# A change to a kernel

A Trainium2 kernel in raw Bass. Each change is traced through the code before it is run; then its result is given, and at the end why.

## The inputs

From the reference program:

~~~python
D_MODEL = 1024
BATCH = 1
SEQ = 512
DEPTH = 2
DEC_BATCH = 8
DEC_SEQ = 8
PAST_LEN = 2048
PAGE_SIZE = 128
HEAD_DIM = 64
N_HEADS = D_MODEL // HEAD_DIM
H_A = N_HEADS // 2
KVH_A = 2
G_A = H_A // KVH_A
H_B = N_HEADS - H_A
CMP_LEN = 32
CMP_STRIDE = 16
CMP_HIDDEN = 2 * HEAD_DIM
SEL_LEN = 64
SEL_TOP = 16
WIN_A = 512
DIL_CONFIGS = ((128, 1), (512, 4), (2048, 16))
WIN_B = 2048
D_FF = 4 * D_MODEL
BLOCK = 128
RMS_EPS = 1e-6
NEG = -1e30
FORCE = 1e9
SCALE = HEAD_DIM ** -0.5
SPLITS = (H_A * HEAD_DIM, 2 * KVH_A * HEAD_DIM, 2 * KVH_A * HEAD_DIM, 2 * KVH_A * HEAD_DIM,
          3 * H_A, H_B * HEAD_DIM, 2 * H_B * HEAD_DIM)
D_IN = sum(SPLITS)
kernel_name = 'nsa_dilated_hybrid_decode'
_drawn_inputs = setup_inputs
def setup_inputs(seed: int = 0) -> dict:
    key = jax.random.key(seed)
    ks = jax.random.split(key, 20)
    n_pages = PAST_LEN // PAGE_SIZE
    n_used = DEC_BATCH * n_pages
    n_pool = -(-(n_used * 5) // 4)
    nrm = jax.random.normal
    f32 = jnp.float32
    page_table = jax.random.permutation(ks[0], n_pool)[:n_used].reshape(DEC_BATCH, n_pages).astype(jnp.int32)
    return {
        'x_prompt': nrm(ks[1], (BATCH, SEQ, D_MODEL), f32),
        'x_sample': nrm(ks[2], (DEC_BATCH, DEC_SEQ, D_MODEL), f32),
        'cache_kv_cmp': nrm(ks[3], (DEPTH, n_pool, PAGE_SIZE, 2, KVH_A, HEAD_DIM), f32),
        'cache_kv_sel': nrm(ks[4], (DEPTH, n_pool, PAGE_SIZE, 2, KVH_A, HEAD_DIM), f32),
        'state_kv_win': nrm(ks[5], (DEPTH, DEC_BATCH, min(WIN_A, PAST_LEN), 2, KVH_A, HEAD_DIM), f32),
        'state_kv_dil': nrm(ks[6], (DEPTH, DEC_BATCH, min(WIN_B, PAST_LEN), 2, H_B, HEAD_DIM), f32),
        'page_table': page_table,
        'norm_attn': 1.0 + 0.02 * nrm(ks[7], (DEPTH, D_MODEL), f32),
        'w_in': nrm(ks[8], (DEPTH, D_MODEL, D_IN), f32) * D_MODEL ** -0.5,
        'cmp_pe': 0.1 * nrm(ks[9], (DEPTH, 2, CMP_LEN, HEAD_DIM), f32),
        'cmp_w1': nrm(ks[10], (DEPTH, 2, CMP_LEN, HEAD_DIM, CMP_HIDDEN), f32) * (CMP_LEN * HEAD_DIM) ** -0.5,
        'cmp_w2': nrm(ks[11], (DEPTH, 2, CMP_HIDDEN, HEAD_DIM), f32) * CMP_HIDDEN ** -0.5,
        'w_out': nrm(ks[12], (DEPTH, D_MODEL, D_MODEL), f32) * D_MODEL ** -0.5,
        'norm_mlp': 1.0 + 0.02 * nrm(ks[13], (DEPTH, D_MODEL), f32),
        'w_up': nrm(ks[14], (DEPTH, D_MODEL, D_FF), f32) * D_MODEL ** -0.5,
        'w_down': nrm(ks[15], (DEPTH, D_FF, D_MODEL), f32) * D_FF ** -0.5,
        'norm_final': 1.0 + 0.02 * nrm(ks[16], (D_MODEL,), f32),
    }
def setup_inputs(seed=0):
    import zlib
    import numpy as np
    out = dict(_drawn_inputs(seed))
    spreads = {}
    factors = {}
    for name, (base, spread) in spreads.items():
        noise = np.random.default_rng([zlib.crc32(name.encode()), seed]).standard_normal(out[name].shape)
        drawn = base * np.exp(spread * noise) if base else spread * noise
        out[name] = __import__('jax').numpy.asarray(drawn.astype(out[name].dtype))
    for name, factor in factors.items():
        out[name] = (out[name] * factor).astype(out[name].dtype)
    return out
~~~

## The kernel

This version passes the check below. Parts that the changes do not touch are left out, as marked.

~~~python
from contextlib import ExitStack
import concourse.bass as bass
import numpy as np
from concourse import mybir
F32 = mybir.dt.float32
I32 = mybir.dt.int32
ALU = mybir.AluOpType
ACT = mybir.ActivationFunctionType
X = mybir.AxisListType.X
ds = bass.ds
P = 128
D = 1024
KT = D // P
DEPTH = 2
SEQ = 512
NB, NS = 8, 8
ROWS_S = NB * NS
PAST = 2048
PAGE = 128
NPG = PAST // PAGE
POOL = 160
HD = 64
NT = 5
# ... lines 24 to 30 left out
WIN = 512
# ... lines 32 to 40 left out
NZ = len(Z_CHUNKS) * NT
NZT = 5 * NT
FIRST = ("ident", "mhalf", "all_ones")
STG = 4
# ... lines 45 to 49 left out
NU = len(UNITS)
U_UP, U_END = 4, NU
WS, SS = 4, 3
STEPS_A, STEPS_D = 8, 4
STEPS, ROUNDS = STEPS_A + STEPS_D, 4
AHEAD, TO_T, TO_PV = 4, 3, 4
STEPS_L = ROUNDS * STEPS
TD_PTC, TD_SD, TD_PTW, TD_PTD, TD_PTS, TD_N = 0, 1, 2, 3, 4, 6
TD_BANK = {TD_PTC: 1, TD_SD: 0, TD_PTW: 1, TD_PTD: 0, TD_PTS: 1, TD_PTS + 1: 0}
SC_KTC, SC_S, SC_NEW, SC_WIN, SC_VC, SC_IMP, SC_SEL, SC_LEAST, SC_SUM, SC_OUT, SC_N = 0, 1, 2, 3, 4, 5, 6, 8, 9, 10, 11
# ... lines 60 to 66 stand in the diff
K_NEAR = NEAR + NS
AT_NEAR, AT_FAR = P, P + K_NEAR
KEYS_D = AT_FAR + FAR
KA, KB = 4 * P + 16 * K_NEAR, 16 * FAR
BATCH_ROWS, at_ = {}, 0
for piece_, n_ in (("dilated_k", P * (KA + 2 * KB)), ("dilated_v_last", P * CH), ("dilated_v", NEAR * (ND_TILES - 1) * CH),
# ... lines 73 to 141 left out
        self.sem, self.per, self.unit = ctx.enter_context(nc.semaphore(name)), per, unit
    def at(self, i, k):
        return i * (self.per * self.unit) + (k * self.unit + 1)
def build(nc, i, o):
    ctx = ExitStack()
    with ctx:
        def sb(name, *shape, dt=F32):
            return ctx.enter_context(nc.sbuf_tensor(name, list(shape), dt))
        def load_sem(name, per):
            return Count(ctx, nc, name, per, 16)
        def ev(name, per):
            return Count(ctx, nc, name, per)
        const = {n: sb("c_" + n, *a.shape) for n, a in constants().items() if n in FIRST}
        packed, at = sb("constants", *shape_constants()["constants"].shape), 0
# ... lines 156 to 158 left out
                at += a.shape[1]
        ident, slopes = const["ident"], const["slopes"]
# ... lines 161 to 169 stand in the diff
        ncbias = sb("ncbias", P, 2)
        gate = sb("gate", P, NT, 24)
        sgate = sb("sgate", P, NB, 3)
        ktcp = sb("ktcp", P, 2, NCK_P)
        vcp = sb("vcp", 2 * NCK_P, 128)
        qd = sb("qd", P, NB, 64)
        qdb = sb("qdb", P, 4, NB, NS, 2)
# ... lines 177 to 186 left out
        zone = sb("zone", P, 21900)
        def part(at, *shape, rows=slice(0, P)):
            n = int(np.prod(shape))
            v = zone[rows, at:at + n]
            if len(shape) == 1:
                return v
            names = "abcd"[:len(shape)]
            return v.rearrange(f"p ({' '.join(names)}) -> p {' '.join(names)}",
                               **dict(zip(names[1:], shape[1:])))
# ... lines 196 to 199 left out
        W = 11328
# ... lines 201 to 203 left out
        stg_at = W + 8100
# ... lines 205 to 219 left out
        he, hid = part(m, 256), part(m + 256, 2, 256)
        ktc, vc = part(m + 768, 128), part(m + 896, 128)
        s_c = part(m + 1024, 128, rows=slice(0, 64))
        ptc = part(m + 1152, 64)
        s_win = part(m + 1216, 576, rows=high)
        s_d = part(m + 2048, KEYS_D)
        d_own = part(m + 1792, 512)
        o_own = part(m + 2496, 2, P)
# ... lines 228 to 233 stand in the diff
        uT = [part(9216, KT, TOK), part(13824, KT, TOK)]
        m1_sb, m16_sb, m167_sb = part(18432, 2, HALF), part(19008, 2, HALF), part(19584, 2, HALF)
        c22_sb, c21_sb, c12_sb = part(20160, 2, HALF), part(20736, 2, HALF), part(21312, 2, HALF)
        n_at = (9216, 13824)
        xsq, xsum = [part(a, 2, 2, TOK) for a in n_at], [part(a + 4 * TOK, TOK) for a in n_at]
        scales = part(n_at[1] + 5 * TOK, NT, P)
# ... lines 240 to 246 stand in the diff
        x_ld = [load_sem(f"rows_loaded{t}", 0) for t in range(NT)]
        gain_ld, comp_ld = load_sem("gains_loaded", 0), load_sem("compression_loaded", 3)
# ... lines 249 to 251 left out
        x_tr, x_put, x_h = ev("rows_transposed", 2 * NT), ev("rows_kept", 2 * NT), ev("rows_gained", 2 * NT)
        sq, sq_pair, sq_add = ev("squares", 8), ev("squares_paired", 3), ev("squares_added", 4)
        n_sum, n_eps, n_pow = ev("norm_sums", 1), ev("norm_means", 1), ev("norm_powers", 1)
        n_rec, n_diag, n_scale = ev("norm_inverses", 1), ev("norm_diagonals", 1), ev("norm_scales", 2)
        h_rdy, w_gain = ev("gained", 16), ev("weights_gained", 16)
        z_mm = ev("z_products", NZ)
        z_stg = ev("z_staged", NZ)
        z_tr = ev("z_transposed", NZT)
        z_te = ev("z_transposed_kept", NZT)
        z_v = ev("z_values_kept", 3 * NT - 1)
        g_exp = ev("gates_exp", NT)
# ... lines 263 to 268 left out
        z_out = [load_sem(f"z_stored{s}", slot_n[s]) for s in range(STG)]
# ... lines 270 to 275 left out
        hid_p, hexp_p, hdone_p = ev("prompt_hidden", 2), ev("prompt_hidden_exp", 2), ev("prompt_hidden_done", 2)
        kvc_p, kvc_pk = ev("prompt_compressed", 2), ev("prompt_compressed_kept", 2)
        a_s, a_sb, a_e = ev("scores", STEPS_L), ev("scores_biased", 2 * STEPS_L), ev("probs", 2 * STEPS_L)
        a_w, a_n = ev("row_weights", STEPS_L), ev("probs_weighted", 2 * STEPS_L)
        a_t, a_o = ev("probs_transposed", 2 * STEPS_L), ev("outputs", STEPS_L)
        a_pt = ev("first_head_kept", STEPS_L), ev("second_head_kept", STEPS_L)
        c_s, c_b, c_e, c_w, c_n, c_t, c_k = (ev("chunk_" + n, ROUNDS) for n in (
            "scores", "scores_biased", "probs", "row_weights", "probs_weighted", "probs_transposed", "probsT_kept"))
        a_bias = ev("head_bias", 8)
        a_q, a_g = ev("pair_copies", 12), ev("pair_gates", ROUNDS)
        s_q, s_clear = ev("batch_queries", 1), ev("query_strips_cleared", 1)
        og_a, og_d = ev("sparse_pair_kept", ROUNDS), ev("dilated_pair_kept", ROUNDS)
        sel_ld, win_ld = load_sem("selected_loaded", NPG), load_sem("window_loaded", 1)
        kda_ld, kdb_ld = load_sem("dilated_ka_loaded", 2), load_sem("dilated_kb_loaded", 1)
        vd_ld = load_sem("dilated_v_loaded", 4)
# ... lines 291 to 296 stand in the diff
        s_bm = ev("selection_bias", 1)
        s_mask = ev("selection_mask", 1)
        s_gs = ev("group_sums_scaled", 1)
        s_least, s_pad = ev("half_max", 1), ev("selected_padded", 1)
        d_scaled, o_scaled = ev("dilated_out_scaled", 1), ev("sparse_out_scaled", 2)
        oa_full, od_full = ev("sparse_out", 1), ev("dilated_out", 1)
        pts_act, ptk_act = ev("selected_probs_kept", 1), ev("probsT_of_batch_kept", 5)
        kv_act = ev("chunk_keys_values_kept", 2)
# ... lines 305 to 311 stand in the diff
        m1_kept, m_taken = ev("m1_kept", NU), ev("unit_banks_taken", 6 * NU)
        x_add, acc_add, r_mul = ev("residual_added", 12 + 32), ev("blocks_added", 24), ev("blocks_scaled", 32)
        th_rdy, td_rdy = ev("h_combined", 20), ev("u_combined", 16)
        u_relu, u_sq = ev("u_relu", 16), ev("u_squared", 16)
        tail = ev("last_weights_used", 1)
        y_tr, y_kept = ev("final_transposed", 2 * NT), [ev(f"final_kept{n}", NT) for n in range(2)]
        fin_out = [load_sem(f"final_stored{n}", 1) for n in range(2)]
        win_out = load_sem("window_state_stored", 0)
        waits_taken_sp, waits_taken_act, waits_taken_pool, waits_taken_pe, waits_taken_dve = (
            ctx.enter_context(nc.semaphore(f"waits_taken_{e}")) for e in ("sp", "act", "pool", "pe", "dve"))
# ... lines 322 to 333 stand in the diff
            for c in by_engine[name]:
                eng.sem_inc(c.sem, 1)
        block = ctx.enter_context(nc.Block())
        def z_kind(n):
            return Z_CHUNKS[n // NT][0], n % NT
# ... lines 339 to 343 left out
        def load_window(eng, l, b):
            eng.dma_start(kw_sb.rearrange("p g f -> p (g f)"), of_batch("window", l, b, P)).then_inc(win_ld.sem, 16)
# ... lines 346 to 475 left out
        def _(act):
# ... lines 477 to 511 left out
            def out_rows(n, l):
                kind, t = z_kind(n)
                R, L = ROWS[t], ds(l, 1)
# ... lines 515 to 545 left out
            def project(l):
                for n in range(NZ):
                    kind, t = z_kind(n)
                    R = ROWS[t]
# ... lines 550 to 583 left out
            def prompt_hidden_exp(l):
                for s in range(2):
# ... lines 586 to 588 left out
                    nc.scalar.activation(he[:, 0:2 * NCK_P], bank[2 + s][:, 0:2 * NCK_P], ACT.Exp,
                                         scale=-1.0, bias=ncbias[:, s:s + 1]).then_inc(hexp_p.sem, 1)
            def step_probs(l, g, m):
                n, w, slot = g * STEPS + m, step_keys(m), m % 4
                for k in range(2):
                    act.wait_ge(a_sb.sem, a_sb.at(l, 2 * n + k + 1))
                    at = 2 * slot + k
                    nc.scalar.activation(
                        p_sb[:, slot, k, 0:w], p_sb[:, slot, k, 0:w], ACT.Exp, scale=-1.0,
                        bias=stat[:, 16 + at:17 + at], accum_out=stat[:, 32 + at:33 + at]).then_inc(a_e.sem, 1)
            def keep_first_head(l, g, m):
# ... lines 600 to 603 left out
                copy(p_pt[m % 2][:, 0, 0:w], bank[4][:, 0:w]).then_inc(a_pt[0].sem, 1)
            def keep_pair(l, g, q, B, done):
# ... lines 606 to 613 stand in the diff
                        step_probs(l, *in_round(g, m))
                    if m == 6:
                        act.wait_ge(c_b.sem, c_b.at(l, g + 1))
                        nc.scalar.activation(p_c, p_c, ACT.Exp).then_inc(c_e.sem, 1)
                    if m == 9:
                        act.wait_ge(c_t.sem, c_t.at(l, g + 1))
                        copy(p_ptc, bank[7][low, :]).then_inc(c_k.sem, 1)
# ... lines 621 to 624 left out
            for t in range(NT):
                R = ROWS[t]
# ... lines 627 to 633 left out
            act.sem_inc(h_rdy.sem, 16)
            act.dma_start(packed[:], i["constants"]).then_inc(c_ld.sem, 16)
            act.dma_start(pages[0:1, :], i["page_table"].rearrange("(o b) g -> o (b g)", o=1)).then_inc(c_ld.sem, 16)
            with act.Fori(0, DEPTH) as l:
                project(l)
                prompt_steps(l, 0, 2, AHEAD, False)
# ... lines 640 to 653 stand in the diff
                        nc.scalar.activation(scores, scores, ACT.Exp, scale=-1.0, bias=stat[rows, 23 + n:24 + n],
                                             accum_out=stat[rows, 27 + n:28 + n]).then_inc(s_exp.sem, 1)
                    act.wait_ge(kda_used.sem, kda_used.at(it, 1))
                    act.dma_start(kda[:, 0:KB], of_batch("dilated_k", l, b, P)[:, KA + KB:]).then_inc(kda_ld.sem, 16)
                    act.wait_ge(sc_full.sem, sc_full.at(it, SC_KTC + 1))
                    copy(ktc, bank[SC_BANK[SC_KTC]][:, 0:P]).then_inc(kv_act.sem, 1)
                    act.wait_ge(sc_used.sem, sc_used.at(it, U_S + 1))
# ... lines 661 to 670 left out
                    copy(ptw[0:64, 4, :], B[0:64, 256:320]).then_inc(ptk_act.sem, 1)
                    act.wait_ge(td_used.sem, td_used.at(it, 1))
                    probs(s_d, 3, slice(0, P))
                    if more:
                        act.wait_ge(td_full.sem, td_full.at(it, TD_SD + 1))
                        load_dilated_k(act, l, b + 1)
                    act.wait_ge(td_full.sem, td_full.at(it, TD_PTD + 1))
# ... lines 678 to 697 stand in the diff
                for u, (kind, c, j) in enumerate(UNITS):
                    if u + 1 < NU and u + 1 != U_UP:
                        keep_m1(l, u + 1)
                    if kind == "up":
                        act.wait_ge(m_taken.sem, m_taken.at(l, 6 * u + 6))
# ... lines 703 to 718 left out
            for t in range(NT):
                R = ROWS[t]
                act.wait_ge(y_tr.sem, y_tr.at(0, 2 * t + 2))
                nc.scalar.activation(x_rows[0:R, t, CH:D], bank[2 * (t % 2) + 1][0:R, :], ACT.Copy,
                                     scale=stat[0:R, 8 + t:9 + t]).then_inc(y_kept[1].sem, 1)
# ... lines 724 to 732 left out
        def _(pool):
# ... lines 734 to 757 left out
            with pool.Fori(0, DEPTH) as l:
# ... lines 759 to 761 left out
                for n in range(NZ):
# ... lines 763 to 765 left out
                    if n == NZT + 1:
                        pool.wait_ge(z_te.sem, z_te.at(l, NZT))
                        pool.sem_inc(waits_taken_pool, 1)
                        pair_copy(p_q, qaT[:, 0:1, :]).then_inc(a_q.sem, 1)
                    R = ROWS[t]
                    src, at, w = {"cs": (384, 0, 128), "wg": (128, 128, 128), "vb": (0, 256, 512)}[kind]
                    if t == 4:
                        src = {"cs": 128, "wg": 0}[kind]
                    dst = vst[:, t, at:at + w] if t < 4 else vsm[:, at:at + w]
# ... lines 775 to 780 stand in the diff
                    pool.wait_ge(a_w.sem, a_w.at(l, n + 1))
                    pool.sem_inc(waits_taken_pool, 1)
                    for k in range(2):
                        p = p_sb[:, slot, k, 0:w]
                        inverse = sm[:, 2 * slot + k:2 * slot + k + 1]
                        if m < STEPS_A:
                            last = nc.gpsimd.tensor_scalar(p, p, inverse, p_gate[:, m % 4, k, 1 + m // 4:2 + m // 4],
# ... lines 788 to 792 left out
                def pair_round(g, more):
# ... lines 794 to 800 left out
                    for m in range(STEPS):
# ... lines 802 to 819 left out
                        if m == 9 and more:
                            pool.wait_ge(a_s.sem, a_s.at(l, g * STEPS + STEPS_A))
                            pool.sem_inc(waits_taken_pool, 1)
                            pair_copy(p_q, qaT[:, ds(g + 1, 1), :]).then_inc(a_q.sem, 1)
                pool.wait_ge(g_rdy.sem, g_rdy.at(l, 3))
                pool.sem_inc(waits_taken_pool, 1)
# ... lines 826 to 831 stand in the diff
                    for a, block in ((0, 0), (0, 1), (0, 3), (1, 1), (1, 3), (2, 0)):
                        half = min(block, 1)
# ... lines 834 to 863 left out
                with pool.Fori(0, NB - 1) as b:
                    it = l * NB + b
                    selection_bias(it)
                    pool.wait_ge(sc_full.sem, sc_full.at(it, SC_SEL + 2))
                    pool.wait_ge(td_full.sem, td_full.at(it, TD_SD + 1))
                    pool.sem_inc(waits_taken_pool, 1)
                    batch_queries(b + 1)
# ... lines 871 to 876 stand in the diff
                pool.sem_inc(waits_taken_pool, 1)
# ... lines 878 to 884 left out
        def _(pe):
            begin(pe, "tensor")
            mm, tr = nc.tensor.matmul, nc.tensor.transpose
            def rows_transposes():
                for t in range(NT):
                    R = ROWS[t]
# ... lines 891 to 1016 left out
            def z_transposes(l, n):
# ... lines 1018 to 1020 left out
                R = ROWS[t]
# ... lines 1022 to 1135 left out
            def step_outputs(l, g, m):
# ... lines 1137 to 1144 left out
                for c in range(w // P):
                    for k, rows in enumerate((low, high)):
                        if m < STEPS_A:
                            at = m // 4 * P + k * HD
                            v, B, first = vst[:, c, at:at + HD], bank[6], m == 0
                        else:
                            v, B, first = p_vd[:, c, k * HD:(k + 1) * HD], bank[7], m == STEPS_A
# ... lines 1152 to 1161 left out
            def chunk_probs_transposes(l, g):
                pe.wait_ge(c_n.sem, c_n.at(l, g + 1))
                pe.sem_inc(waits_taken_pe, 1)
                for t in range(4):
                    last = tr(bank[7][low, t * P:(t + 1) * P], p_c[:, t].rearrange("p k n -> p (k n)"), ident[:])
                last.then_inc(c_t.sem, 1)
            def chunk_outputs(l, g):
# ... lines 1169 to 1183 stand in the diff
                        step_scores(l, *in_round(g, m))
                    if m == 5:
                        chunk_scores(l, g)
                    if m >= TO_T and (m - TO_T < STEPS or not ends):
                        step_transposes(l, *in_round(g, m - TO_T))
                    if ends and m == STEPS:
# ... lines 1190 to 1210 stand in the diff
            rows_transposes()
            pe.wait_ge(x_h.sem, x_h.at(0, 2 * NT))
            with pe.Fori(0, DEPTH) as l:
                project(l)
                pe.wait_ge(z_stg.sem, z_stg.at(l, NZ))
                pe.sem_inc(waits_taken_pe, 1)
# ... lines 1217 to 1226 left out
                def batch(it, more):
# ... lines 1228 to 1259 left out
                    pe.wait_ge(kv_act.sem, kv_act.at(it, 1))
                    pe.sem_inc(waits_taken_pe, 1)
                    mm(bank[SC_BANK[SC_S]][low, 0:P], q_a, ktc, start=True, stop=True).then_inc(sc_full.sem, 1)
                    B = bank[SC_BANK[SC_NEW]]
                    mm(B[high, 0:64], q_a, knw[:], start=True, stop=True, skip_group_check=True)
# ... lines 1265 to 1274 stand in the diff
                                  start=(k == 0), stop=(k == 1), skip_group_check=True)
                    last.then_inc(sc_full.sem, 1)
                    pe.wait_ge(s_gs.sem, s_gs.at(it, 1))
                    pe.sem_inc(waits_taken_pe, 1)
                    mm(bank[SC_BANK[SC_IMP]][:, 0:P], gs[:], s_c, start=True, stop=True).then_inc(sc_full.sem, 1)
                    pe.wait_ge(td_used.sem, td_used.at(it, 0))
# ... lines 1281 to 1283 left out
                    for u in range(2):
                        pe.wait_ge(sc_used.sem, sc_used.at(it, (U_S, U_WIN)[u] + 1))
                        pe.sem_inc(waits_taken_pe, 1)
                        for h, rows in enumerate((low, high)):
                            last = mm(bank[SC_BANK[SC_SEL + u]][rows, :], q_a,
                                      kvsel[:, 8 * h + 4 * u:8 * h + 4 * u + 4, 0:128], start=True, stop=True,
                                      skip_group_check=True)
# ... lines 1291 to 1298 left out
                    for c in range(5):
                        R = P if c < 4 else 64
# ... lines 1301 to 1343 left out
                    tr(B[low, 64:P], s_sel[low, PAST // 2:PAST // 2 + 64], ident[low, 0:64])
                    mm(B[:, 0:1], const["both_halves"][:], stat[:, 31:32], start=True, stop=True,
# ... lines 1346 to 1352 stand in the diff
                            pe.wait_ge(td_used.sem, td_used.at(it, 2))
                        if c == 4:
                            pe.wait_ge(pts_act.sem, pts_act.at(it, 1))
                        for h, rows in enumerate((low, high)):
                            mm(O[rows], pts[:, c, rows], kvsel[:, 8 * h + c, 128:256], start=(c == 0),
                               stop=(c == 7 and h == 1), skip_group_check=True)
                    pe.wait_ge(sc_used.sem, sc_used.at(it, U_SUM + 1))
# ... lines 1360 to 1366 stand in the diff
                    for p in range(4):
                        mm(B[:, 32 + p * NS:32 + (p + 1) * NS], d_own[:, p * P:(p + 1) * P], const["own_step"][:],
                           start=(p == 0), stop=False, skip_group_check=True)
                    for e in range(2):
                        if e:
                            pe.wait_ge(o_scaled.sem, o_scaled.at(it, 2))
                        last = mm(B[:, 0:32], o_own[:, e, :], const["own_query"][:], start=False, stop=(e == 1),
# ... lines 1374 to 1382 stand in the diff
                pe.wait_ge(og_d.sem, og_d.at(l, ROUNDS))
# ... lines 1384 to 1389 left out
            for t in range(NT):
                R = ROWS[t]
# ... lines 1392 to 1403 left out
        def _(dve):
# ... lines 1405 to 1409 left out
                def next(self):
                    self.k += 1
                    return self.count.at(self.rnd, self.first + self.k)
# ... lines 1413 to 1663 left out
            for t in range(NT):
                R = ROWS[t]
# ... lines 1666 to 1673 left out
            with dve.Fori(0, DEPTH) as l:
# ... lines 1675 to 1724 left out
                dve.sem_inc(waits_taken_dve, 1)
# ... lines 1726 to 1728 left out
                with dve.Fori(0, ROUNDS - 1) as g:
                    prompt_steps(l, g, AHEAD, STEPS + AHEAD, False)
# ... lines 1731 to 1747 stand in the diff
                    order = Order(ch_s, it)
                    new, put = ds(b * 64, 64), ds(b * NS + SEQ, NS)
                    def new_scores(dst, src, bias, least):
                        V.scalar_tensor_tensor(dst, src, -1.0, bias, ALU.mult, ALU.add).then_inc(order.sem, 1)
                        dve.wait_ge(order.sem, order.next())
# ... lines 1753 to 1831 left out
                    dve.wait_ge(oa_full.sem, oa_full.at(it, 1))
                    dve.sem_inc(waits_taken_dve, 1)
                    own_rows(1, bank[3][:, 0:P], sm[:, 27:28])
                    B = small(SC_OUT)
                    V.tensor_copy(hT[:, :, put], B[:, 0:64].rearrange("p (q t) -> p q t", q=8)).then_inc(sc_used.sem, 1)
                    dve.wait_ge(sc_used.sem, sc_used.at(it, U_OUT + 1))
# ... lines 1838 to 1843 stand in the diff
                    hidden_batch(l * NB + b + 1, HID_BANK)
                batch(NB - 1)
                dve.wait_ge(out_put.sem, out_put.at(l * NB + NB - 1, 1))
                for q in range(4):
                    combine_tokens(l, hT, t_h, th_rdy, 0, q)
# ... lines 1849 to 1873 left out
            for t in range(NT):
                R = ROWS[t]
# ... lines 1876 to 1878 left out
def laid_out(inputs):
    a = {n: np.asarray(v) for n, v in inputs.items()}
    put = {n: a[n] for n in ("x_prompt", "x_sample", "page_table", "w_in")}
    both = np.stack([a["norm_attn"], a["norm_mlp"]], 1).reshape(2 * DEPTH, D)
# ... lines 1883 to 1889 left out
    def unit(kind, c, j):
# ... lines 1891 to 1894 left out
            w = w[:, c * D:(c + 1) * D, :]
# ... lines 1896 to 1903 stand in the diff
        v = v.reshape(v.shape[:-2] + (P,))
        return np.concatenate([np.swapaxes(k, -1, -2), v], -1)
    put["cache_kv_sel"] = kt_and_v(a["cache_kv_sel"])
    win = a["state_kv_win"]
    window = kt_and_v(win.reshape(DEPTH, NB, 4, P, 2, 2, HD)).transpose(0, 1, 3, 2, 4)
    put["state_kv_win"] = win.reshape(DEPTH, NB, WIN, 256)
    dil = a["state_kv_dil"]
    put["state_kv_dil"] = dil.reshape(DEPTH, NB, PAST, D)
    last = dil[:, :, PAST - P:]
# ... lines 1913 to 1943 left out
~~~

## The check

Each version is built for the chip and then run in the instruction-level simulator with its race detector on. The run must end, and the outputs must be finite and agree with the reference within bounds. A version can fail by a data race, a semaphore race, a deadlock, NaN or inf, wrong values, a read of memory that it has not written, or a refusal by the build. The simulator fills memory that was never written with NaN and refuses most reads of bytes that still belong to an earlier tile.

## Change 1, to the kernel above

~~~diff
--- before.py
+++ after.py
@@ -60,7 +60,7 @@
 SC_BANK = {SC_KTC: 2, SC_S: 4, SC_NEW: 2, SC_WIN: 5, SC_IMP: 3, SC_SEL: 4, SC_SEL + 1: 5, SC_VC: 7, SC_LEAST: 2, SC_SUM: 2,
            SC_OUT: 6}
 U_S, U_NEW, U_WIN, U_IMP, U_SEL, U_LEAST, U_SUM, U_OUT, U_N = 0, 1, 2, 3, 4, 6, 7, 8, 9
-HID_BANK, FIRST_HID = (4, 5), (2, 3)
+HID_BANK, FIRST_HID = (4, 5, 7), (2, 3, 1)
 EX_CMP, EX_WIN, EX_DIL, EX_SEL = 1, 2, 3, 4
 ND_TILES, ND_A = 13, 5
 NEAR, FAR = 96, 96
@@ -161,9 +161,10 @@
         xT = sb("xT", P, KT, TOK)
         hT = sb("hT", P, KT, TOK)
         gains = sb("gains", P, 2 * DEPTH + 1, KT)
-        w1_combos = sb("w1", P, SS * 3 * 4 * P)
-        w1 = w1_combos[:, 0:2 * 16 * 128].rearrange("p (s i h) -> p s i h", s=2, i=16)
-        combos = w1_combos[:].rearrange("p (s b k c) -> p s b k c", s=SS, b=3, k=4)
+        w1_combos = sb("w1", P, 3 * 2 * 8 * P)
+        w1 = w1_combos[:, 0:2 * 16 * P].rearrange("p (s i h) -> p s i h", s=2, i=16)
+        w1_sum = w1_combos[:, 2 * 16 * P:].rearrange("p (s i h) -> p s i h", s=2, i=8)
+        combos = w1_combos[:, 0:SS * 3 * 4 * P].rearrange("p (s b k c) -> p s b k c", s=SS, b=3, k=4)
         w2 = sb("w2", P, 2, HD)
         pe_in = sb("pe_in", P, 2, 16)
         cbias = sb("cbias", P, 2)
@@ -228,6 +229,15 @@
         kw_sb = part(stg_at, 4, 256)
         ptw = part(stg_at + 1024, 5, 64)
         ptd = part(stg_at + 1344, 3, P)
+        at_sums = 6656 + KA + KB
+        second = part(at_sums, 2, 2, 65)
+        summed = part(at_sums + 260, 2, 2, P)
+        hes = [he, part(stg_at + 1728, 256)]
+        assert at_sums + 772 <= W and stg_at + 1984 <= 21900
+        def by_page(v):
+            return v.rearrange("p k (g m) -> p k g m", m=4)
+        def by_head(v):
+            return v.rearrange("p (g k m) -> p k g m", k=2, m=4)
         gb, gm = part(m + 2496, 192, rows=low), part(m + 2048, 192)
         x_rows = part(0, NT, D)
         t_h, t_d = part(0, 4, 4, HALF), part(4608, 4, 4, HALF)
@@ -240,7 +250,7 @@
         assert W + 4760 <= m and m + 2752 <= stg_at and stg_at + 2048 <= 21900
         wunit = ring[:].rearrange("p r f -> p (r f)").rearrange("p (s b k c) -> p s b k c", s=WS, b=4, k=4)
         raw = ring[:, 0, :]
-        rawt = raw.rearrange("p (g s k i n) -> p g s k i n", g=NPG, s=2, k=2, i=8)
+        rawt = raw.rearrange("p (g s i e x) -> p g s i e x", g=NPG, s=2, i=8, e=2)
         kvsel = ring[:, 1, :].rearrange("p (g f) -> p g f", g=NPG)
         bank = [ctx.enter_context(nc.psum_tensor(f"bank{n}", [P, 512], F32)) for n in range(8)]
         first_ld, c_ld = load_sem("first_constants_loaded", 0), load_sem("constants_loaded", 0)
@@ -291,6 +301,9 @@
         kd_new = ev("dilated_new_keys", 1)
         td_full, td_used = ev("bank01_full", TD_N), ev("bank01_used", 2)
         sc_full, sc_used = ev("small_banks_full", SC_N), ev("small_banks_used", U_N)
+        w1_add = ev("compress_weights_added", 1)
+        h_second, h_first, raw_sum = ev("second_half_products", 2), ev("first_half_products", 2), ev("raw_pairs_added", 2)
+        h_pad, h_kept, h_sum = ev("second_half_padded", 1), ev("second_half_kept", 1), ev("hidden_summed", 2)
         h_full, s_hexp, h_done = ev("hidden_full", 2), ev("hidden_exp", 2), ev("hidden_done", 2)
         s_exp = ev("sample_probs", 4)
         s_max = ev("sample_max", 2)
@@ -305,7 +318,7 @@
         out_put = ev("sample_out_kept", 1)
         win_pv = ev("window_out", 1)
         kda_used = ev("dilated_ka_used", 1)
-        ch_h = ev("vector_order_hidden", 4)
+        ch_h = ev("vector_order_hidden", 6)
         ch_l, ch_a, ch_s = ev("vector_order_layer", CH_L), ev("vector_order_prompt", CH_A), ev("vector_order_batch", CH_S)
         s_comb = ev("weights_combined", 4 * NU)
         ma_full, mb_full, mc_full = ev("bank_a_full", 2 * NU), ev("bank_b_full", 3 * NU), ev("bank_c_full", 2 * NU)
@@ -322,12 +335,12 @@
         by_engine = {
             "sync": [first_ld, *x_ld, gain_ld, comp_ld, *w_ld, *u_ld, copies, raw_p, raw_ld, sel_ld,
                      win_ld, kda_ld, kdb_ld, vd_ld, win_out],
-            "scalar": [c_ld, x_put, sq, h_rdy, w_gain, m1_kept, z_stg, g_exp, hexp_p, a_e, a_pt[0], c_e, c_k, og_a, og_d, s_hexp, s_exp, pts_act, ptk_act, kv_act, u_relu, u_sq, y_kept[1], *z_out, *fin_out],
-            "gpsimd": [n_pow, z_v, s_bm, s_comb, a_q, a_g, a_n, c_n, s_q, s_clear, s_pad, kd_new],
+            "scalar": [c_ld, x_put, sq, h_rdy, w_gain, m1_kept, z_stg, g_exp, hexp_p, a_e, a_pt[0], c_e, c_k, og_a, og_d, h_kept, s_hexp, s_exp, pts_act, ptk_act, kv_act, u_relu, u_sq, y_kept[1], *z_out, *fin_out],
+            "gpsimd": [n_pow, z_v, s_bm, s_comb, a_q, a_g, a_n, c_n, s_q, s_clear, s_pad, kd_new, w1_add, raw_sum],
             "tensor": [x_tr, n_sum, n_scale, z_mm, z_tr, sg_mm, ct_p, hid_p, kvc_p, a_s, a_t, a_o, c_s, c_t, td_full,
-                       h_full, sc_full, oa_full, od_full, ma_full, mb_full, mc_full, tail, y_tr, win_pv, kda_used],
+                       h_second, h_first, h_full, sc_full, oa_full, od_full, ma_full, mb_full, mc_full, tail, y_tr, win_pv, kda_used],
             "vector": [cleared, x_h, sq_pair, sq_add, n_eps, n_rec, n_diag, z_te, g_rdy, sg_rdy, pb_rdy, xt_p, hdone_p, kvc_pk, a_sb, a_w, a_pt[1], c_b, c_w, a_bias,
-                       td_used, sc_used, s_max, s_mask, s_gs, h_done, s_least, d_scaled, o_scaled, out_put, ch_l, ch_a, ch_s, ch_h, m_taken, x_add, acc_add, r_mul, th_rdy, td_rdy,
+                       td_used, sc_used, s_max, s_mask, s_gs, h_pad, h_sum, h_done, s_least, d_scaled, o_scaled, out_put, ch_l, ch_a, ch_s, ch_h, m_taken, x_add, acc_add, r_mul, th_rdy, td_rdy,
                        y_kept[0]],
         }
         def begin(eng, name):
@@ -606,8 +619,15 @@
                 act.wait_ge(a_o.sem, a_o.at(l, g * STEPS + done))
                 act.sem_inc(waits_taken_act, 1)
                 return copy(hT[:, ds(q, 1), 0:SEQ].rearrange("p o c -> p (o c)"), B[:])
+            def keep_second(it, at):
+                act.wait_ge(h_second.sem, h_second.at(it, 2))
+                for s in range(2):
+                    last = copy(by_page(second[:, s, :, 0:64]), by_head(bank[at][:, s * P:(s + 1) * P]))
+                last.then_inc(h_kept.sem, 1)
             def prompt_steps(l, g, first, last, ends):
                 for m in range(first, last):
+                    if ends and m == STEPS + 2:
+                        keep_second(l * NB, FIRST_HID[0])
                     if m >= TO_T and (m - TO_T < STEPS or not ends):
                         keep_first_head(l, *in_round(g, m - TO_T))
                     if m < STEPS or not ends:
@@ -640,14 +660,13 @@
                 with act.Fori(0, ROUNDS - 1) as g:
                     prompt_steps(l, g, AHEAD, STEPS + AHEAD, False)
                 prompt_steps(l, ROUNDS - 1, AHEAD, STEPS + AHEAD, True)
-                def hidden_exp(it, at):
+                def hidden_exp(it, at, between=None):
                     for s in range(2):
-                        act.wait_ge(h_full.sem, h_full.at(it, s + 1))
-                        act.wait_ge(h_done.sem, h_done.at(it, s))
-                        nc.scalar.activation(
-                            he.rearrange("p (k n) -> p k n", k=2),
-                            bank[at[s]][:, 0:258].rearrange("p (k n) -> p k n", k=2)[:, :, 1:129],
-                            ACT.Exp, scale=-1.0, bias=ncbias[:, s:s + 1]).then_inc(s_hexp.sem, 1)
+                        act.wait_ge(h_sum.sem, h_sum.at(it, s + 1))
+                        nc.scalar.activation(hes[s].rearrange("p (k n) -> p k n", k=2), summed[:, s], ACT.Exp, scale=-1.0,
+                                             bias=ncbias[:, s:s + 1]).then_inc(s_hexp.sem, 1)
+                        if s == 0 and between is not None:
+                            between()
                 def batch(b, more):
                     it = l * NB + b
                     def probs(scores, n, rows):
@@ -678,20 +697,22 @@
                     B = bank[TD_BANK[TD_PTD]]
                     for e, R in enumerate((P, K_NEAR, FAR)):
                         copy(ptd[0:R, e, :], B[0:R, e * P:(e + 1) * P]).then_inc(ptk_act.sem, 1)
+                    if more:
+                        act.wait_ge(win_pv.sem, win_pv.at(it, 1))
+                        load_window(act, l, b + 1)
                     act.wait_ge(s_pad.sem, s_pad.at(it, 1))
                     act.wait_ge(s_max.sem, s_max.at(it, 2))
                     probs(s_sel, 4, slice(0, P))
                     act.wait_ge(td_full.sem, td_full.at(it, TD_PTS + 2))
                     copy(pts[:, 4:8, :].rearrange("p c r -> p (c r)"), bank[TD_BANK[TD_PTS + 1]][:]).then_inc(pts_act.sem, 1)
                     if more:
-                        act.wait_ge(win_pv.sem, win_pv.at(it, 1))
                         act.wait_ge(od_full.sem, od_full.at(it, 1))
                         load_dilated_v(act, l, b + 1)
                         load_last_v(act, l, b + 1)
-                        load_window(act, l, b + 1)
                 hidden_exp(l * NB, FIRST_HID)
                 with act.Fori(0, NB - 1) as b:
                     batch(b, True)
+                    keep_second(l * NB + b + 1, HID_BANK[0])
                     hidden_exp(l * NB + b + 1, HID_BANK)
                 batch(NB - 1, False)
                 keep_m1(l, 0)
@@ -775,6 +796,10 @@
                     pool.wait_ge(z_stg.sem, z_stg.at(l, n + 1))
                     pool.sem_inc(waits_taken_pool, 1)
                     nc.gpsimd.tensor_copy(dst, stg[0:R, n % STG, src:src + w]).then_inc(z_v.sem, 1)
+                    if n == 3 * NT - 1:
+                        pool.wait_ge(comp_ld.sem, comp_ld.at(l, 3))
+                        pool.sem_inc(waits_taken_pool, 1)
+                        nc.gpsimd.tensor_tensor(w1_sum, w1[:, :, 0:8, :], w1[:, :, 8:16, :], ALU.add).then_inc(w1_add.sem, 1)
                 pool.wait_ge(c_ld.sem, c_ld.at(0, 2))
                 def weigh(g, m):
                     n, w, slot = g * STEPS + m, step_keys(m), m % 4
@@ -826,6 +851,13 @@
                 with pool.Fori(0, ROUNDS - 1) as g:
                     pair_round(g, True)
                 pair_round(ROUNDS - 1, False)
+                def add_pairs(it):
+                    for s in range(2):
+                        pool.wait_ge(h_second.sem, h_second.at(it, s + 1))
+                        pool.sem_inc(waits_taken_pool, 1)
+                        nc.gpsimd.tensor_tensor(rawt[:, :, s, :, 0, :], rawt[:, :, s, :, 0, :], rawt[:, :, s, :, 1, :],
+                                                ALU.add).then_inc(raw_sum.sem, 1)
+                add_pairs(l * NB)
                 pool.wait_ge(og_d.sem, og_d.at(l, ROUNDS))
                 pool.sem_inc(waits_taken_pool, 1)
                 def batch_queries(b):
@@ -871,6 +903,8 @@
                     pool.wait_ge(s_exp.sem, s_exp.at(it, EX_SEL))
                     pool.sem_inc(waits_taken_pool, 1)
                     pad(it + 1)
+                    pool.wait_ge(s_pad.sem, s_pad.at(it + 1, 1))
+                    add_pairs(it + 1)
                     new_keys(it + 1, b + 1)
                 selection_bias(l * NB + NB - 1)
                 pool.wait_ge(h_full.sem, h_full.at(l * NB + NB - 1, 2))
@@ -1169,15 +1203,28 @@
                 pe.wait_ge(c_k.sem, c_k.at(l, g + 1))
                 pe.sem_inc(waits_taken_pe, 1)
                 mm(bank[6][:], vcp[:], p_ptc, start=False, stop=True, skip_group_check=True)
-            def compress(s, lo, hi, at):
-                out = bank[at][:, 0:258].rearrange("p (k n) -> p k n", k=2)
-                for j in range(lo, hi):
-                    first = 1 if j < 8 else 0
-                    for k in range(2):
-                        last = mm(out[:, k, first:first + P], w1[:, s, j, :], rawt[:, :, s, k, j % 8, :],
-                                  start=(j == 0 and k == 0), stop=(j == 15 and k == 1), skip_group_check=True)
-                if hi == 16:
-                    last.then_inc(h_full.sem, 1)
+            def second_of_even(s, at):
+                out = bank[at[0]][:, s * P:(s + 1) * P]
+                for j in range(8):
+                    last = mm(out, w1[:, s, 8 + j, :], rawt[:, :, s, j, 0, :], start=(s == 0 and j == 0), stop=(j == 7),
+                              skip_group_check=True)
+                last.then_inc(h_second.sem, 1)
+            def first_of_odd(s, at):
+                out = bank[at[1]][:, s * P:(s + 1) * P]
+                for j in range(8):
+                    last = mm(out, w1[:, s, j, :], rawt[:, :, s, j, 1, :], start=(s == 0 and j == 0), stop=(j == 7),
+                              skip_group_check=True)
+                last.then_inc(h_first.sem, 1)
+            def both_of_sum(it, s, at):
+                out = bank[at[2 * s]][:, 2 * P:3 * P]
+                if s == 0:
+                    pe.wait_ge(h_kept.sem, h_kept.at(it, 1))
+                pe.wait_ge(raw_sum.sem, raw_sum.at(it, s + 1))
+                pe.sem_inc(waits_taken_pe, 1)
+                for j in range(8):
+                    last = mm(out, w1_sum[:, s, j, :], rawt[:, :, s, j, 0, :], start=(s == 1 and j == 0), stop=(j == 7),
+                              skip_group_check=True)
+                last.then_inc(h_full.sem, 1)
             def prompt_steps(l, g, first, last, ends):
                 for m in range(first, last):
                     if m < STEPS or not ends:
@@ -1190,21 +1237,22 @@
                         pe.wait_ge(a_sb.sem, a_sb.at(l, 2 * STEPS_L))
                         pe.wait_ge(raw_ld.sem, raw_ld.at(l * NB, NPG))
                         pe.sem_inc(waits_taken_pe, 1)
-                        compress(0, 0, 4, FIRST_HID[0])
+                        second_of_even(0, FIRST_HID)
                     if ends and m == STEPS + 1:
-                        compress(0, 8, 12, FIRST_HID[0])
+                        first_of_odd(0, FIRST_HID)
                     if ends and m == STEPS + 2:
-                        compress(1, 0, 4, FIRST_HID[1])
+                        pe.wait_ge(w1_add.sem, w1_add.at(l, 1))
+                        both_of_sum(l * NB, 0, FIRST_HID)
                     if m == 9:
                         chunk_probs_transposes(l, g)
                     if m >= TO_PV:
                         step_outputs(l, g, m - TO_PV)
                     if ends and m == STEPS:
-                        compress(0, 4, 8, FIRST_HID[0])
+                        second_of_even(1, FIRST_HID)
                     if ends and m == STEPS + 1:
-                        compress(0, 12, 16, FIRST_HID[0])
+                        first_of_odd(1, FIRST_HID)
                     if ends and m == STEPS + 2:
-                        compress(1, 4, 8, FIRST_HID[1])
+                        both_of_sum(l * NB, 1, FIRST_HID)
                     if m == 10:
                         chunk_outputs(l, g)
             pe.wait_ge(first_ld.sem, first_ld.at(0, len(FIRST)))
@@ -1265,10 +1313,12 @@
                     mm(B[low, 64:128], q_a, kns[:], start=True, stop=True, skip_group_check=True).then_inc(
                         sc_full.sem, 1)
                     pe.wait_ge(win_ld.sem, win_ld.at(it, 1))
-                    pe.wait_ge(h_done.sem, h_done.at(it, 2))
+                    pe.wait_ge(h_sum.sem, h_sum.at(it, 2))
                     pe.sem_inc(waits_taken_pe, 1)
                     mm(bank[SC_BANK[SC_WIN]][high, :], q_a, kw_sb[:, :, 0:128], start=True, stop=True).then_inc(
                         sc_full.sem, 1)
+                    pe.wait_ge(h_done.sem, h_done.at(it, 2))
+                    pe.sem_inc(waits_taken_pe, 1)
                     B = bank[SC_BANK[SC_VC]]
                     for k in range(2):
                         last = mm(B[:, k * HD:(k + 1) * HD], hid[:, 1, k * P:(k + 1) * P], w2[:, 1, :],
@@ -1346,7 +1396,7 @@
                        skip_group_check=True).then_inc(sc_full.sem, 1)
                     if more:
                         pe.wait_ge(raw_ld.sem, raw_ld.at(it + 1, NPG))
-                        compress(0, 0, 3, HID_BANK[0])
+                        second_of_even(0, HID_BANK)
                     O = bank[3][:, 0:P]
                     for c in range(8):
                         if c == 0:
@@ -1360,7 +1410,8 @@
                     pe.sem_inc(waits_taken_pe, 1)
                     mm(O[low], ptsn, vsm[:, 0:128], start=False, stop=True, skip_group_check=True).then_inc(oa_full.sem, 1)
                     if more:
-                        compress(0, 3, 11, HID_BANK[0])
+                        second_of_even(1, HID_BANK)
+                        first_of_odd(0, HID_BANK)
                     B = bank[SC_BANK[SC_OUT]]
                     pe.wait_ge(d_scaled.sem, d_scaled.at(it, 1))
                     pe.wait_ge(o_scaled.sem, o_scaled.at(it, 1))
@@ -1374,9 +1425,9 @@
                                   skip_group_check=True)
                     last.then_inc(sc_full.sem, 1)
                     if more:
-                        compress(0, 11, 16, HID_BANK[0])
-                        compress(1, 0, 16, HID_BANK[1])
-                compress(1, 8, 16, FIRST_HID[1])
+                        first_of_odd(1, HID_BANK)
+                        both_of_sum(it + 1, 0, HID_BANK)
+                        both_of_sum(it + 1, 1, HID_BANK)
                 with pe.Fori(0, NB - 1) as b:
                     batch(l * NB + b, True)
                 batch(l * NB + NB - 1, False)
@@ -1731,17 +1782,40 @@
                 prompt_steps(l, ROUNDS - 1, AHEAD, STEPS + AHEAD, True)
                 def hidden_batch(it, at):
                     horder = Order(ch_h, it)
-                    for s in range(2):
+                    def odd_sums(s):
+                        y = summed[:, s].rearrange("p k (g m e) -> p k g m e", m=4, e=2)
+                        first = by_head(bank[at[1]][:, s * P:(s + 1) * P])
+                        V.tensor_tensor(y[:, :, :, :, 0], first, by_page(second[:, s, :, 0:64]), ALU.add).then_inc(horder.sem, 1)
+                        V.tensor_tensor(y[:, :, :, :, 1], first, by_page(second[:, s, :, 1:65]), ALU.add)
+                        return horder.next()
+                    def even_sums(s, added):
+                        y = summed[:, s].rearrange("p k (g m e) -> p k g m e", m=4, e=2)[:, :, :, :, 0]
+                        dve.wait_ge(h_full.sem, h_full.at(it, s + 1))
+                        dve.wait_ge(horder.sem, added)
+                        dve.sem_inc(waits_taken_dve, 1)
+                        V.tensor_tensor(y, by_head(bank[at[2 * s]][:, 2 * P:3 * P]), y, ALU.subtract).then_inc(h_sum.sem, 1)
+                    def inverse(s):
                         dve.wait_ge(s_hexp.sem, s_hexp.at(it, s + 1))
-                        V.tensor_scalar(he, he, 1.0, None, ALU.add).then_inc(horder.sem, 1)
+                        V.tensor_scalar(hes[s], hes[s], 1.0, None, ALU.add).then_inc(horder.sem, 1)
                         dve.wait_ge(horder.sem, horder.next())
-                        V.reciprocal(he, he).then_inc(horder.sem, 1)
+                        V.reciprocal(hes[s], hes[s]).then_inc(horder.sem, 1)
                         dve.wait_ge(horder.sem, horder.next())
+                    def keep(s):
                         V.scalar_tensor_tensor(
-                            hid[:, s, :].rearrange("p (k n) -> p k n", k=2),
-                            bank[at[s]][:, 0:258].rearrange("p (k n) -> p k n", k=2)[:, :, 1:129], cbias[:, s:s + 1],
-                            he.rearrange("p (k n) -> p k n", k=2), ALU.add, ALU.mult).then_inc(h_done.sem, 1)
-                    if horder.k != 4:
+                            hid[:, s, :].rearrange("p (k n) -> p k n", k=2), summed[:, s], cbias[:, s:s + 1],
+                            hes[s].rearrange("p (k n) -> p k n", k=2), ALU.add, ALU.mult).then_inc(h_done.sem, 1)
+                    dve.wait_ge(h_kept.sem, h_kept.at(it, 1))
+                    dve.wait_ge(h_first.sem, h_first.at(it, 2))
+                    dve.sem_inc(waits_taken_dve, 1)
+                    added = odd_sums(0)
+                    even_sums(0, added)
+                    added = odd_sums(1)
+                    inverse(0)
+                    even_sums(1, added)
+                    keep(0)
+                    inverse(1)
+                    keep(1)
+                    if horder.k != 6:
                         raise ValueError(horder.k)
                 def batch(b):
                     it = l * NB + b
@@ -1838,6 +1912,9 @@
                     dve.sem_inc(out_put.sem, 1)
                     if order.k != CH_S or lay.k != CH_L:
                         raise ValueError((order.k, lay.k))
+                V.memset(second[:, :, :, 64:65].rearrange("p s k o -> p (s k) o"), 0.0).then_inc(h_pad.sem, 1)
+                dve.wait_ge(h_pad.sem, h_pad.at(l, 1))
+                dve.sem_inc(waits_taken_dve, 1)
                 hidden_batch(l * NB, FIRST_HID)
                 with dve.Fori(0, NB - 1) as b:
                     batch(b)
@@ -1896,8 +1973,8 @@
         w = w.reshape(DEPTH, 2, 4, P, 2, 4, P)[:, :, :, :, :, j]
         return w.transpose(0, 3, 4, 1, 2, 5).reshape(DEPTH, P, 4 * 4 * P)
     put["w_units"] = np.stack([unit(*u) for u in UNITS], 1)
-    put["cache_kv_cmp"] = a["cache_kv_cmp"].reshape(DEPTH, POOL, 8, 8, 2, 2, 2, HD).transpose(
-        0, 1, 4, 7, 5, 6, 3, 2).reshape(DEPTH, POOL, P, 256)
+    put["cache_kv_cmp"] = a["cache_kv_cmp"].reshape(DEPTH, POOL, 4, 2, 8, 2, 2, 2, HD).transpose(
+        0, 1, 5, 8, 6, 4, 3, 7, 2).reshape(DEPTH, POOL, P, 256)
     def kt_and_v(rows):
         k, v = rows[..., 0, :, :], rows[..., 1, :, :]
         k = k.reshape(k.shape[:-2] + (P,))
~~~

### Trace

1. The hunks in order.
- HID_BANK and FIRST_HID get a third bank: 7 in the batch loop, 1 in the prompt tail.
- w1_combos grows from 4608 to 6144 floats, with w1_sum at 4096..6144. combos stays at 0..4608.
- New zone tiles: second (260 floats), summed (512), hes[1].
- rawt becomes (g s i e x).
- Seven new counters; ch_h goes from 4 to 6; by_engine is extended.
- Act: keep_second, a new hidden_exp, and load_window moved earlier.
- Pool: w1_sum and add_pairs.
- PE: compress becomes second_of_even, first_of_odd and both_of_sum. SC_WIN waits h_sum, and h_done moves to before SC_VC.
- DVE: hidden_batch rewritten, plus a pad memset.
- Host: cache_kv_cmp is permuted.

2. Is the algebra the same? The old code put A·c_n at column n+1 and B·c_n at column n and read columns 1..128, so hidden n = A·c_n + B·c_{n+1}. With even chunks e_m and odd chunks o_m, odd block m needs A·o_m + B·e_{m+1}. Even block m needs A·e_m + B·o_m = (A+B)(e_m+o_m) − A·o_m − B·e_m. odd_sums writes A·o + second[0:64] to the even slot and A·o + second[1:65] to the odd slot. even_sums then computes product minus even slot. The signs agree. For the last block, second[64] = 0, matching the old column 128, which received A·c_127 only.

3. Does the layout agree? A page is reshaped (m4, e2, i8, par2, s2, k2, HD). The transpose 0,1,5,8,6,4,3,7,2 gives (par, HD) as partitions, then s, i, e, k, m: 2·8·2·2·4 = 256. rawt has x = 8 = (k m). A moving operand [P,16,8] yields columns (g k m). by_head regroups these to k g m, and by_page splits 64 into (16,4). The summed index is g·8 + 2m + e, which is the true block number. Shapes match.

4. Are the operands legal? odd_sums and even_sums take one PSUM input and one SBUF input, which fits the Trainium skill's limit of one PSUM tensor input per VectorE instruction (PSUM page). Free dims number at most three. Pool's adds are SBUF only. The memset view merges strides 130 and 65, which is regular.

5. PSUM flags. Bank 4 in a batch: s=0, j=0 of second_of_even has start and clears the bank. Columns 128..255 and then 256..383 come without start, find clear bits and overwrite. first_of_odd does the same in at[1]. both_of_sum(1) has start in at[2], columns 256..383. The Trainium skill's PSUM page gives this start-once idiom for disjoint columns, so the sums are right.

6. Bank conflicts. Act reads bank at[0] only after h_second 2. PE's next write there, both_of_sum(0), waits h_kept. DVE reads at[1] after h_first 2, and at[0] and at[2] after h_full 1 and 2. While DVE reads bank 4, PE writes bank 7. In the next batch, SC_WIN in bank 5 waits h_sum 2, issued after both odd_sums. SC_VC in bank 7 waits h_done 2. SC_S in bank 4 follows kv_act 1, which needs ktc and so keep(0), issued after even_sums(1).

7. Are banks 5 and 7 free when taken? first_of_odd(0) in bank 5 now comes before SC_OUT; formerly bank 5 was written after it. PE has waited U_SUM+1 by then, beyond both U_SEL counts, so the selected scores are read. both_of_sum(1) in bank 7 follows the d_scaled and o_scaled waits. The bank of the dilated output is in left-out lines. In the prompt, banks 1, 2 and 3 follow a_sb at 2·STEPS_L, when all scores have been read.

8. Prompt tail, for deadlock. PE at m=12 does both second_of_even, at m=13 both first_of_odd, at m=14 transposes(11) and then both_of_sum. Act at m=14 calls keep_second after keep_first_head(10), whose transposes PE issued at m=13. PE at m=12 and 13 needs first heads 8 and 9, kept at m=11 and 12. Pool reaches add_pairs after pair_round(3), whose weights need only exps through step 11. No cycle appears.

9. Batch loop. PE in batch it issues the second h_second increment for it+1 after the ptsn product. Act finishes batch(b), including od_full, then keep_second; PE's SC_OUT needs d_scaled, which follows the same dilated output. Pool's add_pairs delays new_keys(it+1), needed only by the next batch. pad(it+1) is issued before it. This closes.

10. In-place raw sum: add_pairs(s) waits h_second(s+1), so PE has read e=0 of that s, and e=1 is only read. PE waits raw_sum(s+1) before the sum. h_full 2 follows every read, so a reload gated on it would be safe; the sync lines are left out.

11. DVE order counts: odd(0)=1, odd(1)=2, inverse(0)=3,4, inverse(1)=5,6, which equals ch_h. even_sums(0) waits 1 and even_sums(1) waits 2. The second add in odd_sums has no increment of its own. Is its result visible to keep(0)? keep(0) comes after waits on increments 3 and 4, of instructions issued later on the same FIFO engine. Act's read of it is behind h_sum, also later. WAR on summed: inverse(1) waited s_hexp 2. WAR on second: Act passed h_sum(it,2) before the next keep_second.

12. Does the w1_sum branch run? It sits at n == 14, so Z_CHUNKS[2] at t=4. The t == 4 map lacks "vb", so vb at t=4 must be skipped, and index 2 must be cs or wg. NZT = 25 with the live check at n = 26 puts vb at index 5. SPLITS order (queries, compressed and selected, window and gates) would make index 2 "wg". The list itself is left out; otherwise PE would hang on w1_add. comp_ld 3 covers the reads, and Pool's visible wait on h_full of batch 7 precedes the overwriting combos.

13. Memory. at_sums = 6656 + 2176 + 1536 = 10368, and +772 = 11140 ≤ 11328. hes[1] = 21156..21412 lies past ptd, in stg slot 3. Its z_out store must have ended; that wait is in left-out lines. SBUF grows 6 KiB per partition and the total cannot be formed. second overlaps uT, but the pad is rewritten every layer.

14. load_window now waits win_pv only. kw_sb's value read is what win_pv marks, and PE issues the window scores earlier. Does win_pv precede the selected-probability transposes on PE? If it did not, Act would block before EX_SEL; the line is left out, though ptw is kept well before.

15. Forecast: nothing printed breaks. The riskiest new access is Pool's in-place write of rawt, closed by `pool.wait_ge(h_second.sem, h_second.at(it, s + 1))`. Remaining doubt lies in unseen lines: the chunk order, slot 3's store, the win_pv position and total space. A pass is expected.

Verdict before the run: it passes the check (chance of passing: 75 in 100).

### Result

The version passed the check. It also gave the right result on a Trainium2 chip.

## Why change 1 passed

A near version failed with a data race:

~~~text
RaceCondition: Single-core race (core 0)
READ(zone) without proper synchronization with prior op WRITE(zone) which is DVE instruction #432, but this READ is only synchronized with DVE instructions through #431.
Prior Instruction I-11896 : DVE Memset out=[dt.float32@zone_set+10432:[[21900, 128], [65, 4]]] mode=Const constant=0 
Current Instruction I-11905 : DVE TensorTensor out=[dt.float32@zone_set+10757:[[21900, 128], [2, 128]]] in=[dt.float32@bank2_set+128:[[512, 128], [4, 2], [8, 16], [1, 4]], dt.float32@zone_set+10369:[[21900, 128], [65, 2], [1, 64]]] op=AluOpType.add 
~~~

From that version to this one (the hunks that bear on the fault; 13 others are left out):

~~~diff
--- before.py
+++ after.py
@@ -305,5 +304,5 @@
         w1_add = ev("compress_weights_added", 1)
         h_second, h_first, raw_sum = ev("second_half_products", 2), ev("first_half_products", 2), ev("raw_pairs_added", 2)
-        h_kept, h_sum = ev("second_half_kept", 2), ev("hidden_summed", 2)
+        h_pad, h_kept, h_sum = ev("second_half_padded", 1), ev("second_half_kept", 1), ev("hidden_summed", 2)
         h_full, s_hexp, h_done = ev("hidden_full", 2), ev("hidden_exp", 2), ev("hidden_done", 2)
         s_exp = ev("sample_probs", 4)
@@ -342,5 +341,5 @@
                        h_second, h_first, h_full, sc_full, oa_full, od_full, ma_full, mb_full, mc_full, tail, y_tr, win_pv, kda_used],
             "vector": [cleared, x_h, sq_pair, sq_add, n_eps, n_rec, n_diag, z_te, g_rdy, sg_rdy, pb_rdy, xt_p, hdone_p, kvc_pk, a_sb, a_w, a_pt[1], c_b, c_w, a_bias,
-                       td_used, sc_used, s_max, s_mask, s_gs, h_sum, h_done, s_least, d_scaled, o_scaled, out_put, ch_l, ch_a, ch_s, ch_h, m_taken, x_add, acc_add, r_mul, th_rdy, td_rdy,
+                       td_used, sc_used, s_max, s_mask, s_gs, h_pad, h_sum, h_done, s_least, d_scaled, o_scaled, out_put, ch_l, ch_a, ch_s, ch_h, m_taken, x_add, acc_add, r_mul, th_rdy, td_rdy,
                        y_kept[0]],
         }
@@ -1773,17 +1783,16 @@
                 def hidden_batch(it, at):
                     horder = Order(ch_h, it)
-                    def sums(s):
+                    def odd_sums(s):
                         y = summed[:, s].rearrange("p k (g m e) -> p k g m e", m=4, e=2)
-                        first = by_head(bank[at[s]][:, P:2 * P])
-                        dve.wait_ge(h_kept.sem, h_kept.at(it, s + 1))
-                        dve.wait_ge(h_first.sem, h_first.at(it, s + 1))
+                        first = by_head(bank[at[1]][:, s * P:(s + 1) * P])
+                        V.tensor_tensor(y[:, :, :, :, 0], first, by_page(second[:, s, :, 0:64]), ALU.add).then_inc(horder.sem, 1)
+                        V.tensor_tensor(y[:, :, :, :, 1], first, by_page(second[:, s, :, 1:65]), ALU.add)
+                        return horder.next()
+                    def even_sums(s, added):
+                        y = summed[:, s].rearrange("p k (g m e) -> p k g m e", m=4, e=2)[:, :, :, :, 0]
+                        dve.wait_ge(h_full.sem, h_full.at(it, s + 1))
+                        dve.wait_ge(horder.sem, added)
                         dve.sem_inc(waits_taken_dve, 1)
-                        V.tensor_tensor(by_page(both), first, by_page(second[:, s, :, 0:64]), ALU.add).then_inc(horder.sem, 1)
-                        V.tensor_tensor(y[:, :, :, :, 1], first, by_page(second[:, s, :, 1:65]), ALU.add)
-                        dve.wait_ge(horder.sem, horder.next())
-                        dve.wait_ge(h_full.sem, h_full.at(it, s + 1))
-                        dve.sem_inc(waits_taken_dve, 1)
-                        V.tensor_tensor(y[:, :, :, :, 0], by_head(bank[at[s]][:, 2 * P:3 * P]), by_page(both),
-                                        ALU.subtract).then_inc(h_sum.sem, 1)
+                        V.tensor_tensor(y, by_head(bank[at[2 * s]][:, 2 * P:3 * P]), y, ALU.subtract).then_inc(h_sum.sem, 1)
                     def inverse(s):
                         dve.wait_ge(s_hexp.sem, s_hexp.at(it, s + 1))
@@ -1899,7 +1913,7 @@
                     if order.k != CH_S or lay.k != CH_L:
                         raise ValueError((order.k, lay.k))
-                dve.wait_ge(og_d.sem, og_d.at(l, ROUNDS))
+                V.memset(second[:, :, :, 64:65].rearrange("p s k o -> p (s k) o"), 0.0).then_inc(h_pad.sem, 1)
+                dve.wait_ge(h_pad.sem, h_pad.at(l, 1))
                 dve.sem_inc(waits_taken_dve, 1)
-                V.memset(second[:, :, :, 64:65].rearrange("p s k o -> p (s k) o"), 0.0)
                 hidden_batch(l * NB, FIRST_HID)
                 with dve.Fori(0, NB - 1) as b:
~~~

A place where this change is easy to break is the pad column of `second`. DVE clears it with `V.memset(second[:, :, :, 64:65]...)`, and DVE itself reads it in the add over `second[:, s, :, 1:65]`. Here the memset carries `.then_inc(h_pad.sem, 1)`, and `dve.wait_ge(h_pad.sem, h_pad.at(l, 1))` stands before `hidden_batch`, so its completion is waited for.

The near version had the memset bare, after the `og_d` wait. Its message names I-11896, the memset at zone offset 10432 (10368 + 64, four steps of 65), and I-11905, a read from 10369 over 2 × 64 elements. That read ends each row on the pad, at 10432 and 10497. The other waits covered DVE only through #431, and the memset is #432.

The rule comes from the message, and the Trainium skill's VectorE page agrees: program order does not make a same-engine read-after-write safe. That page also says one intervening DVE op removed the stale read it measured, and the near version's first add, into `both`, stood between. Harm from the near version on a chip is therefore unclear, and no chip run of it is shown.

Another same-engine chain, the in-place even slot of `summed`, is held by `dve.wait_ge(horder.sem, added)`.

The trace in hindsight. The forecast was right. The recounts hold: 10368, 11140, 21156 to 21412, six `ch_h` increments, 6 KiB of growth.

Steps 2, 6, 10 and 11 carry the pass. One gap remains: no step quotes the `h_pad` wait. Step 2 takes `second[64] = 0`, step 13 says only that the pad is rewritten every layer, and step 15 names Pool's `rawt` write as riskiest.

Steps 7, 10, 12, 13 and 14 rested on left-out lines, and step 12's chunk order was a guess. The passing run settles, for the simulator, that `w1_add` arrives, that `hes[1]` and `win_pv` cause no race or deadlock, and that the build finds room. The chip run gave the right result.

To carry over. When a change adds a constant pad that one VectorE instruction writes and a later one reads, check that a wait on an increment of that write or of a later VectorE compute instruction, or an explicit drain, stands between the write and the first read covering the pad.
